# A change to a kernel

A Trainium2 kernel in Tile. Each change is traced through the code before it is run; then its result is given, and at the end why.

## The inputs

From the reference program:

~~~python
D_MODEL = 1024
BATCH = 1
SEQ = 256
DEPTH = 2
GRID_W = 64
CTX_LEN = 256
N_BRANCH = 4
BRANCH_W = 256
ML_HEADS = 4
ML_DH = 64
ML_CHUNK = 128
CONV_W = 3
DA_HEADS = 4
DA_DK = 32
DA_DV = 64
Q_BLOCK = 128
ROPE_BASE = 10000.0
FN_GROUPS = 4
FN_GD = 64
SG_GROUPS = 4
SG_GD = 64
SG_CHUNK = 128
D_FF = 2816
EPS = 1e-6
COL_SIZES = (2 * ML_HEADS * ML_DH, ML_HEADS * ML_DH, ML_HEADS * ML_DH, 4 * ML_HEADS,
             2 * DA_HEADS * DA_DK, 2 * DA_HEADS * DA_DK, DA_HEADS * DA_DV,
             FN_GROUPS * FN_GD, SG_GROUPS * SG_GD, SG_GROUPS * SG_GD, N_BRANCH * D_MODEL)
IN_WIDTH = sum(COL_SIZES)
kernel_name = 'hybrid_mlstm_diffattn_fnet_sgu_dit_trunk'
_first_inputs = setup_inputs
_narrow_inputs = setup_inputs
~~~

The reference program's inputs, by name, type and shape:

~~~text
x: float32 [1, 256, 1024]
c: float32 [1, 1024]
ctx: float32 [1, 256, 1024]
c_ctx: float32 [1024]
w_ada: float32 [2, 1024, 6144]
b_ada: float32 [2, 6144]
norm_g: float32 [2, 4, 1024]
w_in: float32 [2, 1024, 6672]
ml_conv_w: float32 [2, 3, 512]
ml_conv_b: float32 [2, 512]
ml_gate_b: float32 [2, 2, 2, 4]
ml_norm: float32 [2, 256]
da_lam: float32 [2, 4, 32]
da_subln: float32 [2, 64]
sg_norm: float32 [2, 256]
sg_w: float32 [2, 4, 128, 128]
sg_b: float32 [2, 4, 128]
w_branch: float32 [2, 4, 256, 1024]
w_out: float32 [2, 1024, 1024]
ffn_up: float32 [2, 1024, 5632]
ffn_conv_w: float32 [2, 3, 2816]
ffn_conv_b: float32 [2, 2816]
ffn_down: float32 [2, 2816, 1024]
~~~

## The kernel

This version passes the check below. Parts that the changes do not touch are left out, as marked.

~~~python
import math
from contextlib import ExitStack
import numpy as np
import concourse.bass as bass
import concourse.tile as tile
from concourse import mybir
from concourse._compat import with_exitstack
F32 = mybir.dt.float32
F32R = mybir.dt.float32r
I32 = mybir.dt.int32
AF = mybir.ActivationFunctionType
ALU = mybir.AluOpType
AX = mybir.AxisListType
PSUM = bass.MemoryType.PSUM
D = 1024
KD = 8
T = 512
FF = 2816
KF = 22
EPS = 1e-6
SEGS = ((0, 6), (6, 14), (14, 22))
C_ID, C_MF, C_MB, C_RC, C_RS, C_SEL, C_ONE, C_END = 0, 128, 256, 384, 448, 512, 514, 515
F_DFT, F_CD, F_SD, F_END = 0, 1024, 1152, 1280
V_G, V_BA, V_MW, V_MB, V_FW, V_FB, V_GB, V_END = 0, 32, 80, 92, 96, 162, 184, 185
B_ML, B_SG, B_SUB, B_LAM, B_END = 0, 256, 512, 576, 704
@with_exitstack
def trunk_kernel(ctx: ExitStack, tc: tile.TileContext, I, out):
    nc = tc.nc
    per = ctx.enter_context(tc.tile_pool(name="per", bufs=1))
    vp = ctx.enter_context(tc.tile_pool(name="vp", bufs=2))
    lp = ctx.enter_context(tc.tile_pool(name="lp", bufs=1))
    rawp = ctx.enter_context(tc.tile_pool(name="rawp", bufs=4))
    hip = ctx.enter_context(tc.tile_pool(name="hip", bufs=4))
    lop = ctx.enter_context(tc.tile_pool(name="lop", bufs=4))
    hp = ctx.enter_context(tc.tile_pool(name="hp", bufs=1))
    tiny = ctx.enter_context(tc.tile_pool(name="tiny", bufs=4))
    wk = ctx.enter_context(tc.tile_pool(name="wk", bufs=2))
    mmp = ctx.enter_context(tc.tile_pool(name="mmp", bufs=3, space=PSUM))
    axp = ctx.enter_context(tc.tile_pool(name="axp", bufs=5, space=PSUM))
    cst = per.tile([128, C_END], F32, name="cst")
    idr = per.tile([128, 36], F32R, name="idr")
    ident = cst[:, C_ID:C_ID + 128]
    onec = cst[:, C_ONE:C_ONE + 1]
    def aux(name="aux"):
        return axp.tile([128, 512], F32, tag="aux", name=name)
    def mmb(name="mm"):
        return mmp.tile([128, 512], F32, tag="mm", name=name)
    turn = [0.0, 0.65]
    todo = []
    x = {}
    def open_ada(stack, side):
        pool = stack.enter_context(tc.tile_pool(name="adap", bufs=1, side=side))
        scb = pool.tile([128, 2, 1024], F32, name="scb")
        junk = pool.tile([128, 1024], mybir.dt.bfloat16, name="junk")
        nc.sync.dma_start(out=scb, in_=I["ccb"])
        e = pool.tile([128, 1024], F32, name="ar", tag="ar", bufs=2)
        for st in range(2):
            nc.scalar.activation(out=e, in_=scb[:, st, :], func=AF.Tanh, scale=0.5)
            nc.vector.scalar_tensor_tensor(out=scb[:, st, :], in0=e, scalar=1.0, in1=scb[:, st, :],
                                           op0=ALU.add, op1=ALU.mult)
        return pool, scb, junk
    def tick(n=1, after=None):
        for _ in range(n):
            if todo:
                if after is None:
                    todo.pop(0)()
                else:
                    with tc.issue_after(after):
                        todo.pop(0)()
    def wload(src, n=1024):
        raw = rawp.tile([128, 1024], F32, tag="raw", name="raw")
        nc.sync.dma_start(out=raw[:, :n], in_=src)
        hi = hip.tile([128, 1024], F32R, tag="hi", name="hi")
        lo = lop.tile([128, 1024], F32R, tag="lo", name="lo")
        nc.scalar.copy(hi[:, :n], raw[:, :n])
        turn[0] += turn[1]
        e = nc.vector
        if turn[0] >= 1.0:
            turn[0] -= 1.0
            e = nc.gpsimd
        e.tensor_tensor(out=lo[:, :n], in0=raw[:, :n], in1=hi[:, :n].bitcast(F32), op=ALU.subtract)
        return hi, lo
    def mm3(ps, a, b, start, stop):
        nc.tensor.matmul(ps, a[0], b[0], start=start, stop=False)
        nc.tensor.matmul(ps, a[0], b[1], start=False, stop=False)
        nc.tensor.matmul(ps, a[1], b[0], start=False, stop=stop)
    def gemm(ps, wt, act, c0, c1, ks=range(KD), w0=0, first=True, last=True):
        n = len(ks)
        for i, k in enumerate(ks):
            s = slice((w0 + i) * 128, (w0 + i + 1) * 128)
            mm3(ps, (wt[0][:, s], wt[1][:, s]), (act[k][0][:, c0:c1], act[k][1][:, c0:c1]),
                first and i == 0, last and i == n - 1)
    def rsqrt(v, n, post=None):
        i = tiny.tile([128, 16], I32, tag="rs_i", name="rs_i")
        y = tiny.tile([128, 16], F32, tag="rs_y", name="rs_y")
        q = tiny.tile([128, 16], F32, tag="rs_q", name="rs_q")
        i, y, q = i[:, :n], y[:, :n], q[:, :n]
        nc.vector.tensor_scalar(out=i, in0=v.bitcast(I32), scalar1=1, scalar2=None, op0=ALU.logical_shift_right)
        nc.vector.tensor_scalar(out=y.bitcast(I32), in0=i, scalar1=-1.0, scalar2=float(0x5F3759DF),
                                op0=ALU.mult, op1=ALU.add)
        for _ in range(3):
            nc.vector.tensor_tensor(out=q, in0=y, in1=y, op=ALU.mult)
            nc.vector.scalar_tensor_tensor(out=q, in0=q, scalar=-0.5, in1=v, op0=ALU.mult, op1=ALU.mult)
            nc.vector.scalar_tensor_tensor(out=y, in0=q, scalar=1.5, in1=y, op0=ALU.add, op1=ALU.mult)
        if post is not None:
            nc.vector.tensor_scalar(out=y, in0=y, scalar1=post, scalar2=None, op0=ALU.mult)
        return y
    def rstd_rows(ssq, n):
        nt = n // 128
        st = aux("st")
        for t in range(nt):
            nc.tensor.matmul(st[:, t:t + 1], ssq[:, t * 128:(t + 1) * 128], onec, start=True, stop=True)
        v = tiny.tile([128, 16], F32, tag="rs_v", name="rs_v")[:, :nt]
        nc.vector.tensor_scalar(out=v, in0=st[:, :nt], scalar1=1.0 / D, scalar2=EPS, op0=ALU.mult, op1=ALU.add)
        r = rsqrt(v, nt)
        R = aux("R")
        for t in range(nt):
            nc.tensor.matmul(R[:, t * 128:(t + 1) * 128], r[:, t:t + 1].to_broadcast([128, 128]), ident,
                             start=True, stop=True)
        return R[:, :n]
    def load_layer(l):
        P = {}
        P["vec"] = vp.tile([128, V_END], F32, tag="vec", name="vec")
        nc.sync.dma_start(out=P["vec"], in_=I["vec"][l])
        P["bv"] = lp.tile([128, B_END], F32, tag="bv", name="bv")
        return P
    def load_layer2(l, P):
        nc.sync.dma_start(out=P["bv"], in_=I["bv"][l])
    def ada_first(n, mod, vec, sct, pool):
        ps = aux("ada")
        for kh in range(2):
            raw = pool.tile([128, 1024], F32, tag="ada_w", name="ada_w", bufs=10)
            nc.sync.dma_start(out=raw, in_=I["w_ada"][n, kh])
            for j in range(4):
                nc.tensor.matmul(ps[32 * j:32 * j + 32, 0:256], sct[:, kh * 4 + j, :],
                                 raw[:, j * 256:(j + 1) * 256], start=(kh == 0), stop=(kh == 1),
                                 tile_position=(0, 32 * j))
        sb = pool.tile([128, 256], F32, tag="ada_sb", name="ada_sb", bufs=2)
        nc.vector.tensor_copy(sb, ps[:, 0:256])
        p2 = aux("ada2")
        for i in range(2):
            nc.tensor.matmul(p2[:, 2 * i:2 * i + 2], sb[:, i * 128:(i + 1) * 128], cst[:, C_SEL:C_SEL + 2],
                             start=True, stop=True)
        nc.vector.tensor_tensor(
            out=mod[:, 2 * n:2 * n + 2, :], in0=p2[:, 0:4].rearrange("p (a b) -> p a b", a=2),
            in1=vec[:, V_BA + 2 * n:V_BA + 2 * n + 2].rearrange("p (a o) -> p a o", o=1).to_broadcast([128, 2, 2]),
            op=ALU.add)
    def ada_row(ad, i, m, ns, mod, vec):
        pool, scb, junk = ad
        raw = pool.tile([128, 1024], F32, tag="ar", name="ar", bufs=2)
        nc.sync.dma_start(out=raw, in_=I["w_adaT"][i])
        for st in range(ns):
            nc.vector.scalar_tensor_tensor(out=raw if st == ns - 1 else junk, in0=raw, scalar=0.5, in1=scb[:, st, :],
                                           op0=ALU.mult, op1=ALU.mult, accum_out=mod[:, m, st:st + 1])
        if m % 8 == 7:
            o = mod[:, m - 7:m + 1, 0:ns]
            nc.vector.tensor_tensor(
                out=o, in0=o, op=ALU.add,
                in1=vec[:, V_BA + m - 7:V_BA + m + 1].rearrange("p (a o) -> p a o", o=1).to_broadcast([128, 8, ns]))
    def mod_scale(vec, mod, chunk, gi, plus, ns=2, k0=0, k1=8, o=None):
        if o is None:
            o = vp.tile([128, KD, 2], F32, tag=f"ms{chunk}", name=f"ms{chunk}")
        m = mod[:, 8 * chunk + k0:8 * chunk + k1, 0:ns]
        d = o[:, k0:k1, 0:ns]
        g = vec[:, V_G + 8 * gi + k0:V_G + 8 * gi + k1].rearrange("p (a o) -> p a o", o=1).to_broadcast([128, k1 - k0, ns])
        if plus:
            nc.vector.scalar_tensor_tensor(out=d, in0=m, scalar=1.0, in1=g, op0=ALU.add, op1=ALU.mult)
        else:
            nc.vector.tensor_tensor(out=d, in0=m, in1=g, op=ALU.mult)
        return o
    def ssq(src, n):
        acc = wk.tile([128, 512], F32, tag="acc", name="acc", bufs=2)
        for k in range(KD):
            if k == 0:
                nc.scalar.activation(out=acc[:, :n], in_=src(k), func=AF.Square)
            else:
                sq = wk.tile([128, 512], F32, tag="sq", name="sq")
                nc.scalar.activation(out=sq[:, :n], in_=src(k), func=AF.Square)
                nc.vector.tensor_tensor(out=acc[:, :n], in0=acc[:, :n], in1=sq[:, :n], op=ALU.add)
        return acc
    def modulate(h, k, t, c0, c1, A, B, boff):
        n = c1 - c0
        s = 0 if c0 == 0 else 1
        nc.scalar.activation(out=h[k][0][:, c0:c1], in_=t, func=AF.Identity,
                             bias=B[:, boff + k, s:s + 1], scale=A[:, k, s:s + 1])
        u = wk.tile([128, 512], F32, tag="t2", name="t2")
        nc.vector.tensor_scalar(out=u[:, :n], in0=t, scalar1=A[:, k, s:s + 1],
                                scalar2=B[:, boff + k, s:s + 1], op0=ALU.mult, op1=ALU.add)
        nc.vector.tensor_tensor(out=h[k][1][:, c0:c1], in0=u[:, :n], in1=h[k][0][:, c0:c1].bitcast(F32),
                                op=ALU.subtract)
    def make_h(h, c0, c1, A, B, boff):
        n = c1 - c0
        R = rstd_rows(ssq(lambda k: x[c0][k], n), n)
        for k in range(KD):
            t = wk.tile([128, 512], F32, tag="t1", name="t1")
            nc.vector.tensor_tensor(out=t[:, :n], in0=x[c0][k], in1=R, op=ALU.mult)
            modulate(h, k, t[:, :n], c0, c1, A, B, boff)
    def new_h():
        return [(hp.tile([128, T], F32R, name=f"hh{k}", tag=f"hh{k}"), hp.tile([128, T], F32R, name=f"hl{k}", tag=f"hl{k}"))
                for k in range(KD)]
    class YNorm:
        def __init__(self, pool, width, tag="y"):
            self.y = [pool.tile([128, width], F32, name=f"y{k}", tag=f"{tag}{k}") for k in range(KD)]
            self.acc = {}
        def take(self, m, ps, c0, c1, add=False, final=True):
# ... lines 206 to 209 left out
            else:
                nc.vector.tensor_copy(self.y[m][:, c0:c1], ps)
                src = ps
            if not final:
                return
            for a, b in ((0, 256), (256, 512)):
                lo, hi = max(a, c0), min(b, c1)
                if lo >= hi:
                    continue
                if a not in self.acc:
                    self.acc[a] = wk.tile([128, 512], F32, tag="acc", name="acc", bufs=2)
                    nc.scalar.activation(out=self.acc[a][:, :hi - lo], in_=src[:, lo - c0:hi - c0], func=AF.Square)
                else:
                    sq = wk.tile([128, 512], F32, tag="sq", name="sq")
# ... lines 224 to 226 left out
        def add_to_x(self, c0, c1, G, store=False):
            n = c1 - c0
            s = 0 if c0 == 0 else 1
            R = rstd_rows(self.acc[c0], n)
            for k in range(KD):
                t = wk.tile([128, 512], F32, tag="t1", name="t1")
                nc.vector.tensor_tensor(out=t[:, :n], in0=self.y[k][:, c0:c1], in1=R, op=ALU.mult)
                nc.vector.scalar_tensor_tensor(out=x[c0][k], in0=t[:, :n], scalar=G[:, k, s:s + 1],
                                               in1=x[c0][k], op0=ALU.mult, op1=ALU.add)
                if store:
                    nc.sync.dma_start(out=out[k * 128:(k + 1) * 128, :], in_=x[c0][k])
    mods = {}
    P = [load_layer(0), None]
    mods[0] = vp.tile([128, 48, 2], F32, tag="mod", name="mod")
    def start():
        vec, mod = P[0]["vec"], mods[0]
        with tc.tile_pool(name="stp", bufs=1, side="right") as stp:
            cc = stp.tile([128, KD, 2], F32, name="cc")
            nc.sync.dma_start(out=cc, in_=I["cc"])
            nc.sync.dma_start(out=cst, in_=I["cst"])
            x0 = [stp.tile([128, T], F32, name=f"x0{k}") for k in range(KD)]
            for k in range(KD):
                nc.sync.dma_start(out=x0[k], in_=I["xT"][:, k, :])
            sct = stp.tile([128, KD, 32], F32, name="sct")
            nc.gpsimd.memset(sct, 0.0)
            nc.scalar.activation(out=sct[:, :, 0:2], in_=cc, func=AF.Silu)
            nc.vector.tensor_copy(idr, cst[:, C_ID:C_ID + 36])
            h = new_h()
            A1 = vp.tile([128, KD, 2], F32, tag="ms1", name="ms1")
            pre = []
            for i in range(4):
                if i == 3:
                    pre.extend(wload(I["w_tm"][0, 5, kh]) for kh in range(2))
                for n in (4 + i, i):
                    ada_first(n, mod, vec, sct, stp)
                mod_scale(vec, mod, 1, 0, True, 2, 2 * i, 2 * i + 2, A1)
                if i == 0:
                    R = rstd_rows(ssq(lambda k: x0[k], T), T)
                    for k in range(KD):
                        nc.vector.tensor_tensor(out=x0[k], in0=x0[k], in1=R, op=ALU.mult)
                for k in (2 * i, 2 * i + 1):
                    for c0 in (0, 256):
                        modulate(h, k, x0[k][:, c0:c0 + 256], c0, c0 + 256, A1, mod, 0)
        return h, pre
    def layer(l):
        last = l == 1
        Pl = P[l]
        vec, bv = Pl["vec"], Pl["bv"]
        load_layer2(l, Pl)
        lam_init = 0.8 - 0.6 * math.exp(-0.3 * l)
        TQ = 256 if last else 512
        NTQ = TQ // 128
        mod = mods[l]
        ns = 1 if last else 2
        i0 = 32 if last else -16
        if l == 0:
            h, pre = start()
        else:
            A1 = mod_scale(vec, mod, 1, 0, True)
            pre = None
            h = new_h()
            make_h(h, 0, 256, A1, mod, 0)
            make_h(h, 256, 512, A1, mod, 0)
            es_ctx.close()
        with ExitStack() as es:
            es1 = ExitStack()
            zap = es.enter_context(tc.tile_pool(name="zap", bufs=1))
            brp = es1.enter_context(tc.tile_pool(name="brp", bufs=3, side="right"))
            za = [zap.tile([128, TQ], F32, name=f"za{m}", tag=f"za{m}") for m in range(KD)]
            z = []
            br = {}
            def new_br(g):
                br[g] = [(brp.tile([128, TQ], F32R, name=f"bh{k}", tag=f"bh{k}"),
                          brp.tile([128, TQ], F32R, name=f"bl{k}", tag=f"bl{k}")) for k in range(2)]
            def split_out(dst, src, scale=None):
                if scale is None:
                    nc.scalar.copy(dst[0], src)
                    nc.vector.tensor_tensor(out=dst[1], in0=src, in1=dst[0].bitcast(F32), op=ALU.subtract)
                else:
                    nc.scalar.activation(out=dst[0], in_=src, func=AF.Copy, scale=scale)
                    nc.vector.scalar_tensor_tensor(out=dst[1], in0=src, scalar=scale, in1=dst[0].bitcast(F32),
                                                   op0=ALU.mult, op1=ALU.subtract)
            def tm_proj(i, nt, take, wt=None):
                wt = wt or [wload(I["w_tm"][l, i, kh]) for kh in range(2)]
                for t2 in range(0, nt, 2):
                    ps = mmb()
                    for t in range(2):
                        c = (t2 + t) * 128
                        for k in range(KD):
                            w = wt[k // 4]
                            s = slice((k % 4) * 256, (k % 4 + 1) * 256)
                            mm3(ps[:, t * 256:(t + 1) * 256], (h[k][0][:, c:c + 128], h[k][1][:, c:c + 128]),
                                (w[0][:, s], w[1][:, s]), k == 0, k == KD - 1)
                    take(t2, ps.rearrange("p (t c) -> p t c", t=2))
            def finish_heads(g, hs, t2, wmul, wbc, post):
                sq = wk.tile([128, 512], F32, tag="t1", name="fsq")
                hv = hs[:, t2:t2 + 2, :].rearrange("p t (h d) -> p (t h) d", d=64)
                sv = sq.rearrange("p (a d) -> p a d", d=64)
                nc.gpsimd.tensor_tensor(out=sv, in0=hv, in1=hv, op=ALU.mult)
                v = tiny.tile([128, 16], F32, tag="rs_v", name="rs_v")[:, :8]
                nc.vector.tensor_reduce(out=v, in_=sv, axis=AX.X, op=ALU.add)
                nc.vector.tensor_scalar(out=v, in0=v, scalar1=1.0 / 64, scalar2=EPS, op0=ALU.mult, op1=ALU.add)
                r = rsqrt(v, 8, post)
                nc.vector.tensor_tensor(out=sv, in0=hv, in1=r.rearrange("p (a o) -> p a o", o=1).to_broadcast([128, 8, 64]),
                                        op=ALU.mult)
                nc.gpsimd.tensor_tensor(out=wbc(sq), in0=wbc(sq), in1=wmul, op=ALU.mult)
                for k in range(2):
                    pt = aux("pt")
                    for t in range(2):
                        nc.tensor.transpose(pt[:, t * 128:(t + 1) * 128],
                                            sq[:, t * 256 + k * 128:t * 256 + (k + 1) * 128], ident)
                    c = t2 * 128
                    split_out((br[g][k][0][:, c:c + 256], br[g][k][1][:, c:c + 256]), pt[:, 0:256])
            def merge(g, first=False, final=False, ticks=(1,)):
                wb = None
                for m in range(KD):
                    wt = wload(I["w_gate"][l, m, g])
# ... lines 344 to 347 left out
                    sig = wk.tile([128, 512], F32, tag="sig", name="sig")[:, :TQ]
# ... lines 349 to 351 left out
                    o = za[m] if first else sig
                    at = nc.vector.scalar_tensor_tensor(out=o, in0=sig, scalar=1.0, in1=ps[:, :TQ], op0=ALU.add,
                                                        op1=ALU.mult)
                    if not first:
                        nc.gpsimd.tensor_tensor(out=za[m], in0=za[m], in1=sig, op=ALU.add)
                    if final:
                        split_out(z[m], za[m], 0.5)
                    tick(ticks[m % len(ticks)], at.ins if hasattr(at, "ins") else at)
            def fourier():
                es2 = ExitStack()
                w2 = es2.enter_context(tc.tile_pool(name="w2", bufs=1, side="right"))
                new_br(2)
                ft = w2.tile([128, 4, 256], F32, name="ft")
                dft = w2.tile([128, F_END], F32, name="dft")
                nc.sync.dma_start(out=dft, in_=I["dft"])
                def take_f(t2, ps):
                    nc.scalar.copy(ft[:, t2:t2 + 2, :], ps)
                tm_proj(5, NTQ, take_f, pre)
                for k in range(2):
                    PQ = w2.tile([128, 2, T], F32, name="PQ", tag="PQ", bufs=2)
                    for s in range(NTQ // 2):
                        ps = aux("f1")
                        for t in range(2):
                            nc.tensor.matmul(ps, ft[:, 2 * s + t, k * 128:(k + 1) * 128],
                                             dft[:, F_DFT + 512 * t:F_DFT + 512 * (t + 1)], start=(t == 0), stop=(t == 1))
                        nc.scalar.copy(PQ[:, :, s * 256:(s + 1) * 256], ps.rearrange("p (a b) -> p a b", a=2))
                    ps = aux("f2")
                    nc.tensor.matmul(ps[:, :TQ], dft[:, F_CD:F_CD + 128], PQ[:, 0, :TQ], start=True, stop=False)
                    nc.tensor.matmul(ps[:, :TQ], dft[:, F_SD:F_SD + 128], PQ[:, 1, :TQ], start=False, stop=True)
                    split_out(br[2][k], ps[:, :TQ])
                es2.close()
            def mlstm():
                es2 = ExitStack()
                w2 = es2.enter_context(tc.tile_pool(name="w2", bufs=1, side="right"))
                new_br(0)
                U = w2.tile([128, T], F32, name="mlU", tag="mlU")
                Bt = w2.tile([128, T], F32, name="mlB", tag="mlB")
                NM = w2.tile([128, T], F32, name="mlNM")
                uem = w2.tile([128, 2, 4, 64], F32, name="uem")
                nc.gpsimd.memset(Bt, 0.0)
                nc.gpsimd.memset(NM, 0.0)
                wt = wload(I["w_g16"][l])
                ps = mmb("g16")
                gemm(ps, wt, h, 0, T)
                G = wk.tile([128, 512], F32, tag="sq", name="mlG")
                nc.scalar.activation(out=G, in_=ps, func=AF.Identity, bias=vec[:, V_GB:V_GB + 1], scale=1.0)
                E1 = wk.tile([128, 512], F32, tag="t1", name="mlE")
                L1 = wk.tile([128, 512], F32, tag="t2", name="mlL")
# ... lines 400 to 404 left out
                def scans(dst, src, po, pi, d0, op0, op1, init):
                    for d in range(2):
# ... lines 407 to 411 left out
                        else:
                            rng = (slice(511, 255, -1), slice(255, None, -1))
                            tail = 256
                        for q in range(2):
                            a = d0[i].to_broadcast([4, 256]) if d0 is not None else src[i, rng[q]]
                            nc.vector.tensor_tensor_scan(out=dst[o, rng[q]], data0=a, data1=src[i, rng[q]],
                                                         initial=init if q == 0 else dst[o, tail:tail + 1],
                                                         op0=op0, op1=op1)
                L2 = wk.tile([128, 512], F32, tag="acc", name="mlL2", bufs=2)
# ... lines 421 to 424 left out
                nc.vector.tensor_tensor(out=U[q], in0=Bt[q], in1=G[q], op=ALU.subtract)
                scans(NM, U, (0, 32), (0, 32), None, ALU.min, ALU.min, 0.0)
                EM = wk.tile([128, 512], F32, tag="t1", name="mlEM")
                nc.vector.tensor_tensor(out=EM[q], in0=NM[q], in1=Bt[q], op=ALU.subtract)
# ... lines 429 to 431 left out
                for a, src in enumerate((U, EM)):
                    for t in range(4):
                        nc.tensor.transpose(pv_[:, a, t, 0:36], src[q, t * 128:(t + 1) * 128], cst[0:36, C_ID:C_ID + 36])
                nc.vector.tensor_scalar(out=uem[:, 0, :, 0:36], in0=pv_[:, 0, :, 0:36], scalar1=-1.0, scalar2=None,
                                        op0=ALU.mult)
                nc.vector.tensor_copy(uem[:, 1, :, 0:36], pv_[:, 1, :, 0:36])
                NMr = [w2.tile([128, T], F32R, name=f"NMr{i}", tag=tg)[0:36] for i, tg in ((0, "mlB"), (1, "mlU"))]
# ... lines 439 to 441 left out
                for j in range(4):
# ... lines 443 to 447 left out
                    a = w2.tile([128, T], F32, name=f"qk{j}")
# ... lines 449 to 456 left out
                    nc.scalar.activation(out=a[:, :n], in_=a[:, :n], func=AF.Silu)
                    qk.append(a)
                v1 = w2.tile([128, 4, 4, 65], F32, name="v1")
                nc.gpsimd.memset(v1[:, :, :, 64:65], 1.0)
                def take_v(t2, ps):
                    nc.scalar.copy(v1[:, t2:t2 + 2, :, 0:64], ps.rearrange("p t (h d) -> p t h d", d=64))
                tm_proj(0, 4, take_v)
                wo = w2.tile([128, 4, 256], F32, name="wo")
                def take_o(t2, ps):
                    th = wk.tile([128, 512], F32, tag="t2", name="tho").rearrange("p (t c) -> p t c", t=2)
                    nc.scalar.activation(out=th, in_=ps, func=AF.Tanh, scale=0.5)
                    nc.vector.scalar_tensor_tensor(
                        out=wo[:, t2:t2 + 2, :], in0=th, scalar=1.0,
                        in1=bv[:, B_ML:B_ML + 256].rearrange("p (o c) -> p o c", o=1).to_broadcast([128, 2, 256]),
                        op0=ALU.add, op1=ALU.mult)
                tm_proj(1, NTQ, take_o)
                hs = w2.tile([128, 4, 256], F32, name="hs")
                for hd in range(4):
# ... lines 475 to 477 left out
                    for d in range(2):
                        row = hd + 32 * d
                        nb = aux("nb")
                        for i in range(2):
                            nc.tensor.matmul(nb[:, :TQ], idr[0:36, row:row + 1].to_broadcast([36, 128]), NMr[i][:, :TQ],
                                             start=(i == 0), stop=(i == 1))
                        W = w2.tile([128, 10, 128], F32, name="W", tag="W", bufs=2)
                        mask = cst[:, C_MF:C_MF + 128] if d == 0 else cst[:, C_MB:C_MB + 128]
                        u = lambda j: uem[:, 0, j, row:row + 1]
                        for j in range(NTQ):
# ... lines 488 to 494 left out
                        nc.scalar.activation(out=W[:, 8, :], in_=nb[:, tj * 128:(tj + 1) * 128], func=AF.Exp, bias=u(sj), scale=1.0)
                        if not last:
                            nc.scalar.activation(out=W[:, 9, :], in_=nb[:, (2 + tj) * 128:(3 + tj) * 128], func=AF.Exp,
                                                 bias=u(2 + sj), scale=1.0)
                        Ws.append(W)
                    qT = qk[hd // 2]
                    kT = qk[kc]
                    def mulw(d, a, b, s):
                        nc.vector.scalar_tensor_tensor(out=Ws[d][:, a:b, :], in0=s, scalar=0.125, in1=Ws[d][:, a:b, :],
                                                       op0=ALU.mult, op1=ALU.mult)
                    SL = aux("SL")
                    for j in range(2):
                        nc.tensor.matmul(SL[:, j * 256:(j + 1) * 256], kT[pr, j * 128:(j + 1) * 128], qT[pr, 0:256],
                                         start=True, stop=True)
                    SLv = SL.rearrange("p (b c) -> p b c", c=128)
                    for d in range(2):
                        mulw(d, 0, 2, SLv[:, 0:4:3, :])
                        mulw(d, 8, 9, SLv[:, 1 + d:2 + d, :])
                    for j in (2, 3):
                        SC = aux("SC")
                        nc.tensor.matmul(SC[:, :TQ], kT[pr, j * 128:(j + 1) * 128], qT[pr, 0:TQ], start=True, stop=True)
                        SCv = SC.rearrange("p (b c) -> p b c", c=128)
                        for d in range(2):
# ... lines 518 to 522 left out
                    for d in range(2):
                        row = hd + 32 * d
                        W = Ws[d]
# ... lines 526 to 536 left out
                        de = tiny.tile([128, 4, 1], F32, tag="de", name="de")[:, 0:NTQ]
# ... lines 538 to 547 left out
                        else:
                            tm = wk.tile([128, 512], F32, tag="t2", name="tm")[:, 0:NTQ * 64].rearrange(
# ... lines 550 to 556 left out
            def diff_tiles():
                dp = es3.enter_context(tc.tile_pool(name="dp", bufs=1, side="right"))
                return ([dp.tile([128, nt, 256], F32, name=f"dqk{i}") for i, nt in ((0, NTQ), (1, 4))],
                        dp.tile([128, 4, 256], F32, name="dvt"))
            def diff(dqk, dvt):
                es2 = ExitStack()
                w2 = es2.enter_context(tc.tile_pool(name="w2", bufs=1, side="right"))
                new_br(1)
                lam = tiny.tile([128, 4], F32, tag="lam", name="lam")
                lt = wk.tile([128, 512], F32, tag="t2", name="lt")
# ... lines 567 to 572 left out
                neglam = tiny.tile([128, 1], F32, tag="neglam", name="neglam")
                nc.vector.tensor_scalar(out=neglam, in0=lam[:, 2:3], scalar1=-lam_init, scalar2=None, op0=ALU.add)
                def take_rope(dst):
                    def f(t2, ps):
# ... lines 577 to 579 left out
                        for t in range(2):
                            sw = wk.tile([128, 512], F32, tag="t2", name="sw")[:, 0:256]
# ... lines 582 to 596 left out
                def take_dv(t2, ps):
                    nc.scalar.copy(dvt[:, t2:t2 + 2, :], ps)
                tm_proj(4, 4, take_dv)
                dh = w2.tile([128, 4, 256], F32, name="dh")
                sc = 32 ** -0.5
                def stacked(i, g, nt):
                    sl = w2.tile([128, nt, 4, 32], F32R, name=f"sl{i}", tag=f"sl{i}", bufs=2)
# ... lines 604 to 612 left out
                    o = w2.tile([128, nt * 128], F32R, name=f"st{i}", tag=f"st{i}", bufs=2)
# ... lines 614 to 618 left out
                for hd in range(4):
# ... lines 620 to 622 left out
                    for t in range(NTQ):
                        k0, k1 = (0, 512) if t < 2 else (256, 512)
                        nk = k1 - k0
                        nm = tiny.tile([128, 2], F32, tag="nm", name="nm")
                        sm = tiny.tile([128, 2], F32, tag="sm", name="sm")
# ... lines 628 to 635 left out
                        for c in range(2):
                            E = w2.tile([128, 512], F32, name="E", tag="E", bufs=3)
# ... lines 638 to 649 left out
                        aT = wk.tile([128, 512], F32, name="aT", tag="sq")
                        nc.scalar.copy(aT[:, :nk], pt[:, :nk])
                        for b in range(nk // 128):
                            nc.tensor.matmul(o[:, t * 64:(t + 1) * 64], aT[:, b * 128:(b + 1) * 128],
                                             dvt[:, k0 // 128 + b, hd * 64:(hd + 1) * 64], start=(b == 0),
                                             stop=(b == nk // 128 - 1))
# ... lines 656 to 662 left out
            def sgu():
                es2 = ExitStack()
                w2 = es2.enter_context(tc.tile_pool(name="w2", bufs=1, side="right"))
                new_br(3)
                ug = []
                for j in range(2):
# ... lines 669 to 671 left out
                    a = w2.tile([128, T], F32, name=f"ug{j}")
                    nc.scalar.activation(out=a[:, :TQ], in_=ps[:, :TQ], func=AF.Gelu_apprx_tanh)
                    ug.append(a)
                gv = w2.tile([128, 4, 256], F32, name="gv")
                sgw = w2.tile([128, 4, 128], F32, name="sgw")
                sgb = w2.tile([128, 2, 128], F32, name="sgb")
                nc.sync.dma_start(out=sgw, in_=I["sgw"][l])
                nc.sync.dma_start(out=sgb, in_=I["sgb"][l])
                sums = tiny.tile([128, 8], F32, tag="sums", name="sums")
                def take_sv(t2, ps):
                    for t in range(2):
                        nc.scalar.activation(out=gv[:, t2 + t, :], in_=ps[:, t, :], func=AF.Gelu_apprx_tanh,
                                             accum_out=sums[:, t2 + t:t2 + t + 1])
                tm_proj(6, NTQ, take_sv)
                mean = tiny.tile([128, 4], F32, tag="mean", name="mean")
                nc.vector.tensor_scalar(out=mean[:, :NTQ], in0=sums[:, :NTQ], scalar1=1.0 / 256, scalar2=None, op0=ALU.mult)
                for t in range(NTQ):
                    nc.vector.tensor_scalar(out=gv[:, t, :], in0=gv[:, t, :], scalar1=mean[:, t:t + 1], scalar2=None,
                                            op0=ALU.subtract)
                    sq = wk.tile([128, 512], F32, tag="sq", name="sq")
                    nc.scalar.activation(out=sq[:, :256], in_=gv[:, t, :], func=AF.Square, accum_out=sums[:, 4 + t:5 + t])
                v = tiny.tile([128, 16], F32, tag="rs_v", name="rs_v")[:, :NTQ]
# ... lines 694 to 698 left out
                for k in range(2):
                    ps = aux("sg")
                    for t in range(NTQ):
                        for g in range(2):
                            c = k * 128 + g * 64
                            nc.tensor.matmul(ps[64 * g:64 * g + 64, t * 128:(t + 1) * 128], gv[:, t, c:c + 64],
                                             sgw[:, 2 * k + g, :], start=True, stop=True, tile_position=(0, 64 * g))
                    sp = wk.tile([128, 512], F32, tag="t1", name="sp")
                    nc.vector.tensor_tensor(
# ... lines 708 to 713 left out
            def open_z():
                zp = es.enter_context(tc.tile_pool(name="zp", bufs=1))
                z.extend((zp.tile([128, TQ], F32R, name=f"zh{k}"), zp.tile([128, TQ], F32R, name=f"zl{k}"))
                         for k in range(KD))
            es3 = ExitStack()
            fourier()
            sgu()
            dqk = diff_tiles()
            mlstm()
            merge(2, first=True)
            ad = open_ada(es, "left")
            todo.extend((lambda m=m: ada_row(ad, i0 + m, m, ns, mod, vec)) for m in range(16, 40))
            diff(*dqk)
            es3.close()
            merge(3)
            merge(0)
            open_z()
            merge(1, final=True)
            turn[1] = 0.65
            es1.close()
            tick(len(todo))
            G1 = mod_scale(vec, mod, 2, 1, False, ns)
            A2 = mod_scale(vec, mod, 4, 2, True, ns)
            if l == 0:
                for c0 in (0, 256):
                    xp = (ctx if c0 == 0 else es_ctx).enter_context(tc.tile_pool(name=f"xp{c0}", bufs=1, side="right"))
                    x[c0] = [xp.tile([128, 256], F32, name=f"x{c0}_{k}") for k in range(KD)]
                    for k in range(KD):
                        nc.sync.dma_start(out=x[c0][k], in_=I["xT"][:, k, c0:c0 + 256])
            yn = YNorm(zap, TQ, "za")
            def out_gemm(parts, act, src, yn, ks, w0=0, n=1024, add=False, final=True):
                def one(m, wt, c0, c1):
                    ps = mmb("o")
                    gemm(ps[:, :c1 - c0], wt, act, c0, c1, ks=ks)
                    yn.take(m, ps[:, :c1 - c0], c0, c1, add, final)
                for c0, c1 in parts:
                    for m in range(KD):
                        one(m, wload(src(m), n), c0, c1)
                    yield (c0, c1)
            parts = [(0, 256)] if last else [(0, 256), (256, 512)]
            h2 = new_h()
            for c0, c1 in out_gemm(parts, z, lambda m: I["w_out"][l, m], yn, range(KD)):
                yn.add_to_x(c0, c1, G1)
                make_h(h2, c0, c1, A2, mod, 24)
        if l == 0:
            P[1] = load_layer(1)
            mods[1] = vp.tile([128, 48, 2], F32, tag="mod", name="mod")
        with ExitStack() as es:
            fp = es.enter_context(tc.tile_pool(name="fp", bufs=10))
            ap = es.enter_context(tc.tile_pool(name="ap", bufs=2))
            yp = es.enter_context(tc.tile_pool(name="yp", bufs=1))
            yn = YNorm(yp, TQ)
            def up(i, wa, wg, c0, c1, f):
                n = c1 - c0
                pa = mmb("ua")
                gemm(pa[:, :n], wa, h2, c0, c1)
                pg = mmb("ug")
                gemm(pg[:, :n], wg, h2, c0, c1)
                w = lambda j: vec[:, V_FW + KF * j + i:V_FW + KF * j + i + 1]
                a = ap.tile([128, 512], F32, tag="ca", name="ca")
                nc.scalar.activation(out=a[:, :n], in_=pa[:, :n], func=AF.Identity, bias=vec[:, V_FB + i:V_FB + i + 1],
                                     scale=w(1))
                av = a[:, :n].rearrange("p (s t) -> p s t", t=256)
                pv = pa[:, :n].rearrange("p (s t) -> p s t", t=256)
                nc.vector.scalar_tensor_tensor(out=av[:, :, 1:256], in0=pv[:, :, 0:255], scalar=w(0),
                                               in1=av[:, :, 1:256], op0=ALU.mult, op1=ALU.add)
                nc.vector.scalar_tensor_tensor(out=av[:, :, 0:255], in0=pv[:, :, 1:256], scalar=w(2),
                                               in1=av[:, :, 0:255], op0=ALU.mult, op1=ALU.add)
                nc.scalar.activation(out=a[:, :n], in_=a[:, :n], func=AF.Silu)
                nc.vector.tensor_tensor(out=a[:, :n], in0=a[:, :n], in1=pg[:, :n], op=ALU.mult)
                nc.scalar.copy(f[0][:, c0:c1], a[:, :n])
                nc.gpsimd.tensor_tensor(out=f[1][:, c0:c1], in0=a[:, :n], in1=f[0][:, c0:c1].bitcast(F32), op=ALU.subtract)
            def new_f():
                return (fp.tile([128, TQ], F32R, tag="fh", name="fh"), fp.tile([128, TQ], F32R, tag="fl", name="fl"))
            f = {}
            ad = open_ada(es, "left")
            todo.extend((lambda m=m: ada_row(ad, i0 + m, m, ns, mod, vec)) for m in range(40, 48))
            if l == 0:
                todo.extend((lambda m=m: ada_row(ad, 32 + m, m, 2, mods[1], P[1]["vec"])) for m in range(16))
            def ups(i0, i1):
                for i in range(i0, i1):
                    f[i] = new_f()
                    up(i, wload(I["w_up"][l, i, 0]), wload(I["w_up"][l, i, 1]), 0, TQ, f[i])
                    tick()
            nu = 0
            if not last:
                nu = 4
                for j in range(nu):
                    f[j] = new_f()
                for c0, c1 in parts:
                    for j in range(nu):
                        up(j, wload(I["w_up"][l, j, 0]), wload(I["w_up"][l, j, 1]), c0, c1, f[j])
            for s, (a, b) in enumerate(SEGS):
# ... lines 807 to 810 left out
                if s == 2:
                    G2 = mod_scale(vec, mod, 5, 3, False, ns)
                if s == 0:
                    src = lambda m: I["w_dn0"][l, m]
                else:
                    src = lambda m: I["w_dn"][l, s - 1, m]
                if s < 2:
                    for _ in out_gemm([(0, TQ)], acts, src, yn, range(nk), n=nk * 128, add=s > 0, final=False):
                        pass
                else:
                    for c0, c1 in out_gemm(parts, acts, src, yn, range(nk), add=True, final=True):
                        yn.add_to_x(c0, c1, G2, store=last)
            tick(len(todo))
    es_ctx = ExitStack()
    layer(0)
    layer(1)
def _consts():
    c = np.zeros((128, C_END), np.float64)
    f = np.zeros((128, F_END), np.float64)
    c[:, C_ID:C_ID + 128] = np.eye(128)
    s, t = np.arange(128)[:, None], np.arange(128)[None, :]
    c[:, C_MF:C_MF + 128] = np.where(s <= t, 0.0, -1e30)
    c[:, C_MB:C_MB + 128] = np.where(s >= t, 0.0, -1e30)
    n = np.arange(256)
    ang = 2 * np.pi * ((n[:, None] * n[None, :]) % 256) / 256
    for i in range(2):
        f[:, F_DFT + 512 * i:F_DFT + 512 * i + 256] = np.cos(ang[128 * i:128 * i + 128])
        f[:, F_DFT + 512 * i + 256:F_DFT + 512 * i + 512] = np.sin(ang[128 * i:128 * i + 128])
    g = np.arange(64)
    a64 = 2 * np.pi * ((g[:, None] * g[None, :]) % 64) / 64
    for i in range(2):
        q = slice(64 * i, 64 * i + 64)
        f[q, F_CD + 64 * i:F_CD + 64 * i + 64] = np.cos(a64) / 128
        f[q, F_SD + 64 * i:F_SD + 64 * i + 64] = -np.sin(a64) / 128
    fr = np.float32(10000.0) ** (-np.arange(8, dtype=np.float32) / np.float32(8))
    for i in range(2):
        tok = np.arange(128) + 128 * i
        pos = np.stack([tok // 64, tok % 64], 1).astype(np.float32)
        an = (pos[:, :, None] * fr[None, None, :]).astype(np.float32).reshape(128, 16).astype(np.float64)
        for hf in range(2):
            c[:, C_RC + 32 * i + 16 * hf:C_RC + 32 * i + 16 * hf + 16] = np.cos(an)
            c[:, C_RS + 32 * i + 16 * hf:C_RS + 32 * i + 16 * hf + 16] = np.sin(an) * (-1 if hf == 0 else 1)
    for j in range(4):
        c[32 * j, C_SEL] = 1
        c[32 * j + 1, C_SEL + 1] = 1
    c[:, C_ONE] = 1
    return c.astype(np.float32), f.astype(np.float32)
def _fm(w):
    L, K, N = w.shape
    return w.reshape(L, K // 128, 128, N // 128, 128).transpose(0, 3, 2, 1, 4).reshape(L, N // 128, 128, K)
def _tm(w):
    L, K, N = w.shape
    return w.reshape(L, 2, 4, 128, N // 256, 256).transpose(0, 4, 1, 3, 2, 5).reshape(L, N // 256, 2, 128, 1024)
def _cols(v, n):
    return v.reshape(v.shape[0], n, 128).transpose(0, 2, 1)
def _layout(i):
    A = {}
    a = {k: np.asarray(v) for k, v in i.items()}
    L = 2
# ... lines 870 to 872 left out
    A["cc"] = c2.T.reshape(8, 128, 2).transpose(1, 0, 2)
    A["ccb"] = np.broadcast_to(c2[None], (128, 2, 1024))
    A["cst"], A["dft"] = _consts()
    wa = a["w_ada"]
    A["w_ada"] = _tm(wa[:1, :, :2048])[0]
# ... lines 878 to 898 left out
    vec = np.zeros((L, 128, V_END), np.float32)
# ... lines 900 to 910 left out
    rows = np.concatenate([a["ml_norm"], a["sg_norm"], a["da_subln"], a["da_lam"].reshape(L, 128)], 1)
    A["bv"] = np.broadcast_to(rows[:, None, :], (L, 128, B_END))
    A["sgw"] = a["sg_w"].transpose(0, 3, 1, 2)
    A["sgb"] = np.broadcast_to(a["sg_b"].reshape(L, 2, 2, 1, 128), (L, 2, 2, 64, 128)).transpose(0, 2, 3, 1, 4).reshape(L, 128, 2, 128)
    return {k: np.ascontiguousarray(v) for k, v in A.items()}
def kernel(**inputs):
    import concourse.bacc as bacc
    from concourse.bass_utils import run_bass_kernel_spmd
    arrays = _layout(inputs)
    nc = bacc.Bacc("TRN2", target_bir_lowering=False, num_devices=1)
    I = {n: nc.dram_tensor(n, v.shape, mybir.dt.from_np(v.dtype), kind="ExternalInput").ap() for n, v in arrays.items()}
    out = nc.dram_tensor("outT", (D, 256), F32, kind="ExternalOutput").ap()
    with tile.TileContext(nc) as tc:
        trunk_kernel(tc, I, out)
    r = run_bass_kernel_spmd(nc, [arrays], core_ids=[0])
    return np.ascontiguousarray(np.asarray(r.results[0]["outT"]).T)[None]
~~~

## The check

Each version is built for the chip and then run in the instruction-level simulator with its race detector on. The run must end, and the outputs must be finite and agree with the reference within bounds. A version can fail by a data race, a semaphore race, a deadlock, NaN or inf, wrong values, a read of memory that it has not written, or a refusal by the build. The simulator fills memory that was never written with NaN and refuses most reads of bytes that still belong to an earlier tile. Tile gives a tile its slot at its first write; tiles of one tag take their slots in the order in which the code first writes them, while other ready work may be reordered; a deadlock over slots is found when the kernel is built.

## Change 1, to the kernel above

~~~diff
--- before.py
+++ after.py
@@ -282,11 +282,8 @@
         if l == 0:
             h, pre = start()
         else:
-            A1 = mod_scale(vec, mod, 1, 0, True)
             pre = None
-            h = new_h()
-            make_h(h, 0, 256, A1, mod, 0)
-            make_h(h, 256, 512, A1, mod, 0)
+            h = hn[0]
             es_ctx.close()
         with ExitStack() as es:
             es1 = ExitStack()
@@ -818,10 +815,16 @@
                     for _ in out_gemm([(0, TQ)], acts, src, yn, range(nk), n=nk * 128, add=s > 0, final=False):
                         pass
                 else:
+                    if not last:
+                        A1n = mod_scale(P[1]["vec"], mods[1], 1, 0, True)
+                        hn.append(new_h())
                     for c0, c1 in out_gemm(parts, acts, src, yn, range(nk), add=True, final=True):
                         yn.add_to_x(c0, c1, G2, store=last)
+                        if not last:
+                            make_h(hn[0], c0, c1, A1n, mods[1], 0)
             tick(len(todo))
     es_ctx = ExitStack()
+    hn = []
     layer(0)
     layer(1)
 def _consts():
~~~

### Trace

1. The diff, in order.
   - Hunk 1 (layer 1 entry): drops `A1 = mod_scale(...)`, `new_h()` and both `make_h` calls. `h = hn[0]` replaces them, and `es_ctx.close()` stays.
   - Hunk 2 (feed-forward, s == 2, layer 0): adds `A1n = mod_scale(P[1]["vec"], mods[1], 1, 0, True)` (tag `ms1`, reads `mods[1]` and the layer 1 `vec`), then `hn.append(new_h())` (tags `hh0`..`hl7`). Inside the loop it adds `make_h(hn[0], c0, c1, A1n, mods[1], 0)` (tags `acc`, `sq`, `t1`, `t2`, `aux` among others).
   - Last line: `hn = []` before the layers run.

2. Names. `hn` is assigned before `layer(0)` is called, so the closure finds it. `P[1]` and `mods[1]` are set under `if l == 0:` ahead of the feed-forward block. Layer 0 appends once and layer 1 reads index 0. The names resolve.

3. Slots of the h tiles. `hp` has `bufs=1`, and `h2` holds `hh0`..`hl7`. Is `h2` still needed when `hn[0]` is first written? Its last readers are the `gemm(..., h2, ...)` calls in `up`. The down product reads `acts`, made of the f tiles. Every f tile of segment 2 must be written before `out_gemm` reads it, so all `up` calls precede the first `make_h` write. The slot comes free without needing a later instruction.

4. Other tags. `ms1` sits in `vp` with `bufs=2`: the tile from `start()` is first, `A1n` second. For `acc` (`bufs=2`), part (0,256) makes the norm sum and then `make_h` makes another. Part (256,512) needs a slot whose last reader, the first `rstd_rows`, was traced earlier. `aux` has five banks, and each `rstd_rows` takes two that its own consumers release. No cycle appears.

5. The x tiles. `make_h` for (0,256) reads `x[0]` after `add_to_x` has updated it, and likewise for 256. `es_ctx.close()` comes later in the code than these reads, so the pool for `x[256]` outlives them. No pool is added, and `ms1` and the h tags already had their slots, so the space total stays put.

6. Who writes `mods[1]` before `A1n` reads it? Chunk 1 means `mod[:, 8:16, 0:2]`. The writers are `ada_row(ad, 32 + m, m, 2, mods[1], ...)`, m = 0..15, which run only when `tick` pops them. Before the feed-forward, `tick(len(todo))` empties the list. Then 8 entries (m = 40..47 of layer 0) are appended, followed by 16: 24 in all.

7. Counting the pops. `ups` ticks once per i. In layer 0 `nu = 4`, and those four columns call `up` directly with no tick. Columns 4..21 remain: 18 ticks. By hand: the first pop is m = 40; pops 1..8 finish 40..47; pops 9..16 give m = 0..7 of `mods[1]`, with the bias add at m = 7; pops 17 and 18 give m = 8 and 9. Six entries, m = 10..15, are left, and the printed place that pops them is `tick(len(todo))` after the segment loop.

8. Can lines 807 to 810 hold more ticks? They are left out and call `ups` in some form. Printed evidence: the closing `tick(len(todo))` stands after the loop, and in layer 1 22 ticks already cover 8 entries, so that line has work only for the six layer 0 leftovers. On the printed lines the count is 18.

9. What the read meets. `A1n` is traced with columns 10..15 unwritten and columns 8, 9 lacking their bias, since that add runs only at m = 15. `mods[1]` takes the second `mod` slot of `vp`, a pool open from the start, so nothing earlier filled it. Could Tile place the later writes first? Its dependencies follow trace order: the later `ada_row` writes wait behind this read. So VectorE's `scalar_tensor_tensor` in `mod_scale` reads never-written bytes. Before the change, `mod_scale` ran in layer 1, after the list was emptied.

10. `make_h` also takes bias columns 0..7 of `mods[1]`. Pops 9..16 wrote those, with their bias add, so that read is sound.

11. Weighing. Slots, pool lifetimes and x ordering hold. The certain fault is the early read of `mods[1][:, 10:16]`. NaN in `A1n`, layer 1's h and the output would be its consequence, so the read ranks first. The forecast is a read of unwritten memory; the doubt is an unseen drain in lines 807 to 810.

Verdict before the run: it reads memory that it has not written, or goes out of bounds (chance of passing: 10 in 100).

### Result

The version read memory that it had not written, or went out of bounds.

~~~text
RuntimeError: Attempt to read data for sbuf tensor mod_5156 (id: 764) accessed memory that's partially uninitialized
~~~

## Trying a fix

Step 9 of the trace, on the counts of steps 6 and 7, found this fault. The message's `mod_5156` (id 764) fits the `mods[1]` tile named `mod`, and "partially uninitialized" fits columns 10..15 of 8..15. The six remaining `ada_row` calls must be traced before `A1n`.

~~~diff
--- before.py
+++ after.py
@@ -817,4 +817,5 @@
                 else:
                     if not last:
+                        tick(len(todo))
                         A1n = mod_scale(P[1]["vec"], mods[1], 1, 0, True)
                         hn.append(new_h())
~~~

The list is emptied before `A1n`, so columns 8..15 of `mods[1]` are written and the m = 15 bias add is traced before the read. The closing `tick(len(todo))` then finds an empty list. No tile or pool is added, and the rows use the two `ar` slots of a pool still open. What remains is a slot cycle or wrong values in `make_h` that the first fault hid; the printed order shows neither. Chance of passing: 91 in 100.

The patched version passed the check.

The run confirms that draining the list before `A1n` removes the early read, and that neither a slot cycle nor wrong values stood behind it in the check; the patched version was not run on a chip. The patch cures the fault and keeps the whole change. It gives up only the later place of the remaining rows, now traced before the last down products.

## Why change 1 failed

A read sees only the writes traced before it. Before the change, the closing drain of layer 0 traced the last deferred rows ahead of the `mod_scale` of layer 1.

By the code, a chip would scale with leftover bytes and bias-free columns, so its values would be wrong (not run).

The trace in hindsight. The forecast was right. Step 7 decided it, and step 9 tied the count to the read; both hold. Steps 7 and 8 rested partly on lines 807 to 810, which are left out. The message settles the doubt whether those lines drain the list: they do not before the read. It does not show how many rows were missing, so the exact count of six still rests on those lines. The pass of the patched version, which adds one drain there, agrees. The NaN in the output, named in step 11 as a consequence, was not reached.

To carry over. When a read is moved earlier than a drain of deferred work, count the entries queued and the pops made before the new place, and check that every writer of the bytes which the read takes is among them or was traced earlier.
